# A change to a kernel

A Trainium2 kernel in raw Bass for eight cores. Each change is traced through the code before it is run; then its result is given, and at the end why.

## The inputs

From the reference program:

~~~python
D_MODEL = 1024
BATCH = 1
SEQ = 2048
DEPTH = 1
N_META = 16
GRID_W = 64
D_ATTN = D_MODEL // 2
N_HEADS = 8
N_KV_HEADS = 2
HEAD_DIM = D_ATTN // N_HEADS
KV_GROUP = N_HEADS // N_KV_HEADS
D_KV = N_KV_HEADS * HEAD_DIM
ROPE_AXIS_PAIRS = HEAD_DIM // 4
ROPE_THETA = 10000.0
Q_BLOCK = 128
D_POOL = D_MODEL // 2
POOL_WINDOWS = (2, 4, 8, 16)
N_POOL_GROUPS = len(POOL_WINDOWS)
POOL_GROUP = D_POOL // N_POOL_GROUPS
D_MIX = D_ATTN + D_POOL
D_IN = D_ATTN + 2 * D_KV + D_POOL
D_FF = -(-8 * D_MODEL // (3 * 256)) * 256
EPS = 1e-6
kernel_name = "hybrid_gqa_axialrope_multiscale_pool_swiglu"
_drawn_inputs = setup_inputs
def setup_inputs(seed: int = 0) -> dict:
    key = jax.random.key(seed)
    ks = jax.random.split(key, 14)
    f32 = jnp.float32
    def gain(k, shape):
        return 1.0 + 0.05 * jax.random.normal(k, shape, f32)
    return {
        "x": jax.random.normal(ks[0], (BATCH, SEQ, D_MODEL), f32),
        "meta_tokens": jax.random.normal(ks[1], (N_META, D_MODEL), f32),
        "norm_mix": gain(ks[2], (DEPTH, D_MODEL)),
        "w_in": jax.random.normal(ks[3], (DEPTH, D_MODEL, D_IN), f32) * D_MODEL ** -0.5,
        "q_norm": gain(ks[4], (DEPTH, HEAD_DIM)),
        "k_norm": gain(ks[5], (DEPTH, HEAD_DIM)),
        "attn_out_norm": gain(ks[6], (DEPTH, D_ATTN)),
        "w_pool": jax.random.normal(ks[7], (DEPTH, N_POOL_GROUPS, POOL_GROUP, POOL_GROUP), f32) * POOL_GROUP ** -0.5,
        "pool_scale": gain(ks[8], (DEPTH, D_POOL)),
        "w_out": jax.random.normal(ks[9], (DEPTH, D_MIX, D_MODEL), f32) * D_MIX ** -0.5,
        "norm_ffn": gain(ks[10], (DEPTH, D_MODEL)),
        "w_ffn_in": jax.random.normal(ks[11], (DEPTH, D_MODEL, 2 * D_FF), f32) * D_MODEL ** -0.5,
        "w_ffn_down": jax.random.normal(ks[12], (DEPTH, D_FF, D_MODEL), f32) * D_FF ** -0.5,
        "norm_final": gain(ks[13], (D_MODEL,)),
    }
def setup_inputs(seed=0):
    import zlib
    import numpy as np
    out = dict(_drawn_inputs(seed))
    spreads = {}
    factors = {}
    for name, (base, spread) in spreads.items():
        noise = np.random.default_rng([zlib.crc32(name.encode()), seed]).standard_normal(out[name].shape)
        drawn = base * np.exp(spread * noise) if base else spread * noise
        out[name] = __import__('jax').numpy.asarray(drawn.astype(out[name].dtype))
    for name, factor in factors.items():
        out[name] = (out[name] * factor).astype(out[name].dtype)
    return out
~~~

## The kernel

This version passes the check below. Parts that the changes do not touch are left out, as marked.

~~~python
# ... lines 1 to 4 stand in the diff
F32 = mybir.dt.float32
F32R = mybir.dt.float32r
ACT = mybir.ActivationFunctionType
ALU = mybir.AluOpType
AX = mybir.AxisListType
CORES = 8
P = 128
D = 1024
SEQ = 2048
META = 16
GRID_W = 64
HEADS, KV, HD = 8, 2, 64
HG = HEADS // KV
DA = HEADS * HD
DKV = KV * HD
DP = 512
GROUPS = 4
WINDOWS = (2, 4, 8, 16)
DFF = 2816
EPS = 1e-6
ROPE_THETA = 10000.0
L = META + SEQ
KT = D // P
OWN = SEQ // CORES
HALO = max(WINDOWS) // 2
EXT = META + 2 * HALO
XO = OWN + EXT
UW = OWN + 2 * HALO
CT = OWN // P
REST = CORES - 1
NT = SEQ // P
NKT = NT + 1
PAIRS = CORES + 1
FT = DFF // P
W_TILES = KT + 3 * FT
ROUNDED = 4
RAW = 8
def split_hi(act, hi, src, scale=1.0):
    return act.activation(hi, src, ACT.Copy, scale=scale)
# ... lines 44 to 49 left out
def project(nc, m, a, sem, sb):
    ident, ones, eps, ps = m.ident, m.ones, m.eps, m.ps
    X_RING, T_RING, W_RAW, W_RING, X_PAIRS, KV_RING = ROUNDED, 4, 8, 4, 4, 3
# ... lines 53 to 59 left out
    w_hi = [m.k_st[:, i // 2, SEQ // 2 + i % 2 * DA:SEQ // 2 + (i % 2 + 1) * DA] for i in range(W_RING)]
    w_lo = [m.v_lo[:, i // 2, 8 * (i % 2):8 * (i % 2) + 8].rearrange("p t n -> p (t n)") for i in range(W_RING)]
    o_room = m.o_sb[:].rearrange("p a n -> p (a n)")
    k_tok = o_room[:, 0:2 * CT * DKV].rearrange("p (s t g n) -> p s t g n", s=2, t=CT, g=KV)
    t2 = o_room[:, 2 * CT * DKV:3 * CT * DKV]
    x_hi = m.rounded[:].rearrange("p s (k n) -> p s k n", k=KT)
    x_tok = sb("x_tok", [P, T_RING, D])
    x_low = sb("x_lo", [P, X_RING, D], F32R)
    x_lo = x_low[:].rearrange("p s (k n) -> p s k n", k=KT)
    u_place = lambda x, k: x[:, (2 + k // 2) % X_RING, k % 2 * DP:(k % 2 + 1) * DP]
    wkv_hi = sb("wkv_hi", [P, KT, 2 * DKV], F32R)
    wkv_lo = sb("wkv_lo", [P, KT, 2 * DKV], F32R)
# ... lines 72 to 90 stand in the diff
    own_in = [sem(f"p_own_in{i}") for i in range(OWN_PARTS)]
    wkv_in = [sem(f"p_wkv_in{h}") for h in range(2)]
    x_in = [sem(f"p_x_in{j}") for j in range(X_PAIRS)]
# ... lines 94 to 100 left out
    u_used, u_copied, u_scaled = sem("p_u_used"), sem("p_u_copied"), sem("p_u_scaled")
    x_hi_done, x_lo_done = sem("p_x_hi_done"), sem("p_x_lo_done")
    ss_done, sd_done, rs_done = sem("p_ss_done"), sem("p_sd_done"), sem("p_rs_done")
# ... lines 104 to 117 stand in the diff
    def tiles(i):
        return (0, 1) if i == 0 else (NT,) if i == 1 else (CT * (i - 1), CT * (i - 1) + 1)
    def tiles_until(i):
        return sum(len(tiles(j)) for j in range(i + 1))
# ... lines 122 to 146 left out
        before, after = OWN + META, OWN + META + HALO
        return ((HALO, 0, OWN), (0, before, HALO), (HALO + OWN, after, HALO))
    def wait_u_low(eng, k):
        if k in U_POOL:
            eng.wait_ge(u_pool_lo, U_POOL.index(k) + 1)
        else:
            eng.wait_ge(u_lo_done, k + 1 - sum(c < k for c in U_POOL))
    def sync(sp):
        half = KT // 2
        def load_tokens(n):
            t, r = TILES[n], width(TILES[n])
            if n >= T_RING:
                sp.wait_ge(ss_done, n - T_RING + 1)
            sp.dma_start(x_tok[0:r, n % T_RING, :], a["x_tok"][t * P:t * P + r]).then_inc(tok_in[n % T_RING], 16)
        def load_x(c):
            if c in (2, 3):
                sp.wait_ge(w_lo_done, (c - 1) * W_RAW // 2)
            elif c >= X_PAIRS:
                sp.wait_ge(x_lo_done, CT * (c - X_PAIRS + 1))
            sp.dma_start(x_raw[:, slot_of(c)], a["x_rest"][c]).then_inc(x_in[slot_of(c)], 16)
        def load_u(h):
            sp.wait_ge(x_lo_done, CT * (4 + h))
            for k in range(half * h, half * (h + 1)):
                sp.dma_start(u_raw[:, k, :], a["w_qu"][KT + k]).then_inc(u_in[h], 16)
        sp.dma_start(g_in[:], a["norm_mix"]).then_inc(g_in_in, 16)
        for i, g in enumerate(("q_norm", "k_norm")):
            sp.dma_start(g_row[:, i * HD:(i + 1) * HD], a[g].unsqueeze(0)).then_inc(g_row_in, 16)
        for i in range(OWN_PARTS):
            sp.dma_start(part(m.x_own, i), part(a["x_own"], i)).then_inc(own_in[i], 16)
            for w in range(PART * i, PART * (i + 1)):
# ... lines 177 to 186 stand in the diff
        load_tokens(4)
        sp.dma_start(rope[:, FIRST + 1:], a["rope"][:, FIRST + 1:]).then_inc(rope_in[1], 16)
        for c in range(2, REST):
# ... lines 190 to 192 left out
        for n in range(2 * REST + 1, NKT):
# ... lines 194 to 196 left out
    def scalar(act, q_high, k_one_copy):
# ... lines 198 to 205 left out
        def split_u(k):
            act.wait_ge(u_in[2 * k // KT], 16 * KT // 2)
            act.wait_ge(kv_done, NKT - CT if k < KT // 2 else NKT)
            if k in U_POOL:
                act.wait_ge(u_gained, U_POOL.index(k) + 1)
                split_hi(act, u_place(m.rounded, k), u_raw[:, k, :]).then_inc(u_hi_done, 1)
            else:
                split_hi(act, u_place(m.rounded, k), u_raw[:, k, :], g_in[:, k:k + 1]).then_inc(u_hi_done, 1)
# ... lines 214 to 216 left out
        def split(t):
            c = x_pair(t)
            act.wait_ge(x_in[slot_of(c)], 16 * (c // X_PAIRS + 1))
            if t - X_RING >= CT:
                act.wait_ge(kv_done, TILES.index(t - X_RING) + 1)
            split_hi(act, hi_lo(t)[0], raw_tile(t)).then_inc(x_hi_done, 1)
        def square(n):
            r, x = width(TILES[n]), x_tok[:, n % T_RING, :]
            act.wait_ge(tok_in[n % T_RING], 16 * (n // T_RING + 1))
            act.activation(x[0:r], x[0:r], ACT.Square, accum_out=ss[0:r, n:n + 1]).then_inc(ss_done, 1)
        def deviations(i):
            n0, n1, r = tiles_until(i) - len(tiles(i)), tiles_until(i), width(tiles(i)[0])
            act.wait_ge(ss_done, n1)
            act.activation(sd[0:r, n0:n1], ss[0:r, n0:n1], ACT.Sqrt, scale=1.0 / D, bias=eps[0:r]).then_inc(sd_done, 1)
        def key_square(i):
            n, r = len(tiles(i)), rows(i)
# ... lines 233 to 244 stand in the diff
            split_hi(act, m.k_st[0:HD, :, keys(i)],
# ... lines 246 to 258 stand in the diff
            split_own(i)
            for w in range(PART * i, PART * (i + 1)):
# ... lines 261 to 283 stand in the diff
        for i in range(3, PAIRS):
# ... lines 285 to 292 stand in the diff
            square(2 * i - 1)
            head_norm(i - 1)
            if i == PAIRS - 1:
                split_u(2)
                split_u(3)
            square(2 * i)
# ... lines 299 to 304 stand in the diff
        key_square(PAIRS - 1)
        key_hi(PAIRS - 3)
        split_u(4)
        split_u(5)
        head_norm(PAIRS - 1)
        split_u(6)
        split_u(7)
        key_hi(PAIRS - 2)
        k_one_copy(0)
        key_hi(PAIRS - 1)
        k_one_copy(1)
        act.wait_ge(u_used, KT)
        for u0, c0, n in u_segments():
            act.copy(m.u_sb[:, :, u0:u0 + n], ps[:, U:U + GROUPS, c0:c0 + n]).then_inc(u_copied, 1)
    def vector(dve, chunk_maximum, tail_maximum):
        steps = [0]
        def link(ins):
            steps[0] += 1
            ins.then_inc(dve_step, 1)
            dve.wait_ge(dve_step, steps[0])
        def split_own(i):
            dve.wait_ge(xo_hi_done, i + 1)
            dve.tensor_tensor(part(xo_lo, i), part(m.x_own, i), part(xo_hi, i).bitcast(F32), ALU.subtract).then_inc(xo_lo_done, 1)
        def split_w(w):
            dve.wait_ge(w_hi_done, w + 1)
            dve.scalar_tensor_tensor(w_lo[w % W_RING], w_raw[:, w, :], g_in[:, w:w + 1], w_hi[w % W_RING].bitcast(F32),
                                     ALU.mult, ALU.subtract).then_inc(w_lo_done, 1)
        def split_u(k):
            dve.wait_ge(u_hi_done, k + 1)
            dve.scalar_tensor_tensor(u_place(x_low, k), u_raw[:, k, :], g_in[:, k:k + 1], u_place(m.rounded, k).bitcast(F32),
                                     ALU.mult, ALU.subtract).then_inc(u_lo_done, 1)
        def split_kv(k):
            dve.wait_ge(wkv_hi_done, k + 1)
            dve.scalar_tensor_tensor(wkv_lo[:, k, :], wkv_raw[:, k, :], g_in[:, k:k + 1], wkv_hi[:, k, :].bitcast(F32),
                                     ALU.mult, ALU.subtract).then_inc(wkv_lo_done, 1)
# ... lines 340 to 346 stand in the diff
            g = g_qk[:, which, :]
            dve.tensor_tensor(out[:, :, 0:HD], table[:, :, 0:HD], g.unsqueeze(1).broadcast_to([P, n, HD]), ALU.mult)
            halves = lambda x: x.rearrange("p t (b n) -> p t b n", b=2)
            turned = g.rearrange("p (b n) -> p b n", b=2)[:, ::-1, :].unsqueeze(1).broadcast_to([P, n, 2, HD // 2])
            link(dve.tensor_tensor(halves(out[:, :, HD:]), halves(table[:, :, HD:]), turned, ALU.mult))
        def turned(x):
            return x.rearrange("p h (b n) -> p h b n", b=2)[:, :, ::-1, :]
        def key_post(i):
            n, r, t0, n0 = len(tiles(i)), rows(i), tiles(i)[0], tiles_until(i) - len(tiles(i))
            both = ps[0:r, i % KV_RING, :].rearrange("p (t s g n) -> p t s g n", t=CT, s=2, g=KV)
            k, v = both[:, 0:n, 0], both[:, 0:n, 1]
# ... lines 358 to 370 stand in the diff
                dve.tensor_tensor(half(whole(t2)[:, j]), turned(k[:, j]), sin, ALU.mult)
            for j in range(n):
                last = dve.scalar_tensor_tensor(m.v_lo[0:r, :, t0 + j], v[:, j], rs[0:r, n0 + j:n0 + j + 1],
                                                m.v_hi[0:r, :, t0 + j, 0:HD].bitcast(F32), ALU.mult, ALU.subtract)
            link(last)
            link(dve.tensor_tensor(k, k, rope[0:r, n0:n0 + n, 0:HD].unsqueeze(2).broadcast_to([r, n, KV, HD]), ALU.mult))
            link(dve.tensor_tensor(k, k, whole(t2), ALU.add))
            dve.wait_ge(head_sd, i + 1)
            link(dve.reciprocal(rsh[0:r, 0:n], sdh[0:r, 0:n]))
            if i >= 2:
                dve.wait_ge(kt_done, i - 1)
            dve.tensor_tensor(k_tok[0:r, i % 2, 0:n], k, rsh[0:r, 0:n].unsqueeze(3).broadcast_to([r, n, KV, HD]),
                              ALU.mult).then_inc(k_post, 1)
        def key_lo(i):
            w = keys(i).stop - keys(i).start
# ... lines 386 to 409 stand in the diff
            split_own(i)
            for w in range(PART * i, PART * (i + 1)):
                split_w(w)
        for k in range(KT):
# ... lines 414 to 457 stand in the diff
        steps = [0]
        def split(t):
            pool.wait_ge(x_hi_done, t - CT + 1)
            hi, lo = hi_lo(t)
            pool.tensor_tensor(lo, raw_tile(t), hi.bitcast(F32), ALU.subtract).then_inc(x_lo_done, 1)
        def query_out(j):
# ... lines 464 to 466 left out
            for g in range(KV):
                for dup in range(2):
                    last = pool.tensor_tensor(m.q_raw[:, KV * j + g, :, dup * HD:(dup + 1) * HD],
                                              q_rot[:, j, g * HG * HD:(g + 1) * HG * HD].rearrange("p (h n) -> p h n", n=HD),
                                              rsq[:, j, g * HG:(g + 1) * HG].unsqueeze(2).broadcast_to([P, HG, HD]), ALU.mult)
            last.then_inc(q_post, 1)
        def gain_u(k):
            pool.wait_ge(u_in[2 * k // KT], 16 * KT // 2)
            pool.tensor_scalar(u_raw[:, k, :], u_raw[:, k, :], g_in[:, k:k + 1], None, ALU.mult).then_inc(u_gained, 1)
        def split_u(k):
            pool.wait_ge(u_hi_done, k + 1)
            pool.tensor_tensor(u_place(x_low, k), u_raw[:, k, :], u_place(m.rounded, k).bitcast(F32), ALU.subtract).then_inc(u_pool_lo, 1)
        for t in range(CT, NT):
            split(t)
            if t == CT + 3:
                pool.wait_ge(const_in, 16)
                pool.wait_ge(rs_done, 2)
                for n, o in enumerate((0, 1, NT)):
                    r = width(o)
                    pool.tensor_scalar(rs_diag[0:r, columns(o)], ident[0:r, 0:r], rs[0:r, n:n + 1], None, ALU.mult).then_inc(diag_done, 1)
# ... lines 487 to 490 left out
        for h in range(2):
            for k in U_POOL[2 * h:2 * h + 2]:
                gain_u(k)
            for k in U_POOL[2 * h:2 * h + 2]:
                split_u(k)
        pool.wait_ge(ss_done, NKT)
        pool.wait_ge(u_pool_lo, len(U_POOL))
# ... lines 498 to 503 stand in the diff
            pool.tensor_tensor(m.u_sb[:, :, u0:u0 + n], m.u_sb[:, :, u0:u0 + n],
                               rs_b[:, c0:c0 + n].unsqueeze(1).broadcast_to([P, GROUPS, n]), ALU.mult).then_inc(u_scaled, 1)
        pool.wait_ge(u_scaled, 3)
    def tensor(pe, turn_q, score_tail, first_chunk):
        def queries(k):
# ... lines 509 to 511 left out
            for j in range(CT):
                t = slice(j * P, (j + 1) * P)
                last = matmul3(pe, ps[:, Q + j, :], xo_hi[:, k, t], xo_lo[:, k, t], w_hi[k % W_RING], w_lo[k % W_RING],
                               k == 0, k == KT - 1)
            last.then_inc(w_used, 1)
        def pool_input(k):
            wait_u_low(pe, k)
            hi, lo = u_place(m.rounded, k), u_place(x_low, k)
            for f in range(GROUPS):
                c = slice(f * P, (f + 1) * P)
                last = matmul3(pe, ps[:, U + f, 0:XO], hi[:, c], lo[:, c], xo_hi[:, k, :], xo_lo[:, k, :], k == 0, k == KT - 1)
            last.then_inc(u_used, 1)
        def keys_values(i, j):
# ... lines 525 to 527 left out
            if i >= KV_RING and j == 0:
                pe.wait_ge(k_post, i - KV_RING + 1)
# ... lines 530 to 536 left out
        def turn_keys(i):
            r = rows(i)
            pe.wait_ge(k_post, i + 1)
            if i:
                pe.wait_ge(k_lo_done, i)
            else:
                pe.wait_ge(const_in, 16)
            for g in range(KV):
                for j in range(len(tiles(i))):
                    c0 = g * OWN + j * P
                    last = pe.transpose(ps[0:HD, KTURN, c0:c0 + r], k_tok[0:r, i % 2, j, g], ident[0:r, 0:r])
            last.then_inc(kt_done, 1)
        def spread_norms():
            pe.wait_ge(diag_done, 3)
            for t in (0, 1, NT):
# ... lines 552 to 558 stand in the diff
        pe.matmul(ps[:, KTURN, 0:2 * HD], ones[0:1, :], g_row, start=True, stop=True).then_inc(g_spread, 1)
        for k in range(KT):
            queries(k)
# ... lines 562 to 574 stand in the diff
            if i == TURN_AT:
                pe.wait_ge(q_post, CT)
                turn_q()
            if i == TAIL_AT:
                pe.wait_ge(k_lo_done, 2)
                score_tail()
        pe.wait_ge(m.chunk_max, 2)
        for k in range(3):
# ... lines 583 to 601 stand in the diff
    ROW = 2 * HD
    HALF = SEQ // 2
    CHUNKS = 2 * HG
    SCALE = HD ** -0.5
    RING, P_RING = 9, 7
# ... lines 607 to 616 stand in the diff
    STEPS = CT * KV
    VALUES, MISC = m.VALUES, 7
    HI = 4
    OUT_PAIRS = KT // 2
    POOL_OUT = (0, 1)
    TILE_AT = {t: w for w, t in enumerate(stream_order())}
# ... lines 623 to 626 left out
    ATTENTION, POOLING = 0, 1
    POOL_CUTS = (3, 4)
    LAST = GROUPS // 2
    with ExitStack() as ctx:
        sem = lambda n: ctx.enter_context(nc.semaphore(n))
        ident, ps, q_raw, eps, ones = m.ident, m.ps, m.q_raw, m.eps, m.ones
# ... lines 633 to 636 left out
        with ExitStack() as attention:
# ... lines 638 to 641 left out
            p_lo = sb("p_lo", [P, RING, W], F32R)
            q_lo = sb("q_lo", [HD + 1, KV, W], F32R)
            y_sb = sb("y_sb", [P, GROUPS, OWN])
            window_sums = [sb(f"window_sums{j}", [P, UW]) for j in range(2)]
            corr = sb("corr", [P, GROUPS, HALO])
            wp_raw = sb("wp_raw", [P, GROUPS, P])
# ... lines 648 to 678 left out
        const_in, windows, pooled = sem("a_const_in"), sem("a_windows"), sem("a_pooled")
# ... lines 680 to 688 left out
        pool_lo_done = sem("a_pool_lo_done")
# ... lines 690 to 716 left out
        def low(subtract, eng, s, kt):
            n, r = NKT * s + kt, rows(kt)
            eng.wait_ge(hi_done, n + 1)
            subtract(p_lo[0:r, n % RING, :], probs[0:r, n % P_RING, :], p_hi[0:r, n % RING, :].bitcast(F32),
                     ALU.subtract).then_inc(pool_lo_done if on_pool(n) else lo_done, 1)
        def wait_cut(eng, w):
            if w in POOL_CUTS:
                eng.wait_ge(pool_cut, POOL_CUTS.index(w) + 1)
# ... lines 725 to 734 left out
        def _(sp):
            def load_w(w):
                if w < 2 * OUT_PAIRS:
                    half = POOLING if w < OUT_PAIRS else ATTENTION
# ... lines 739 to 742 left out
                sp.dma_start(dst, src).then_inc(m.w_in[w % RAW], 16)
            first_sync(sp)
            for dst, src in ((m.g_mix, "mix_norm"), (m.g_ffn, "norm_ffn"), (m.g_final, "norm_final")):
                sp.dma_start(dst[:], a[src]).then_inc(m.gains_in, 16)
            sp.wait_ge(m.k_post, PAIRS)
            sp.wait_ge(m.u_used, KT)
            sp.dma_start(corr[:], a["corr"]).then_inc(const_in, 16)
            sp.dma_start(wp_raw[:], a["w_pool"].rearrange("g p n -> p g n")).then_inc(const_in, 16)
            sp.wait_ge(m.x_lo_done, NT - CT)
            for k in (KT - 2, KT - 1):
                m.wait_u_low(sp, k)
            for w in range(RAW):
                load_w(w)
            for w in range(RAW, W_TILES):
                wait_cut(sp, w - RAW)
                load_w(w)
            by_dve = [k for k in range(KT) if k not in POOL_OUT]
            for i, k in enumerate(by_dve):
# ... lines 761 to 763 left out
                sp.wait_ge(y_out_done, i + 1)
                sp.dma_start(a["out"][:, first:k + 1, :], y_out[:, first:k + 1, :]).then_inc(out_store, 16)
            for i, k in enumerate(POOL_OUT):
                sp.wait_ge(y_out_pool, i + 1)
                sp.dma_start(a["out"][:, k:k + 1, :], y_out[:, k:k + 1, :]).then_inc(out_store, 16)
            sp.wait_ge(out_store, 16 * (len(by_dve) // 2 + len(by_dve) % 2 + len(POOL_OUT)))
        @block.gpsimd
        def _(pool):
            def ones_row(g):
# ... lines 773 to 784 stand in the diff
                            pool.wait_ge(y_copied, 1)
                            pool.tensor_tensor(sq_y[:], y_sb[:], y_sb[:], ALU.mult).then_inc(sq_y_done, 1)
                        else:
                            pool.wait_ge(sq_y_done, i)
                            n = GROUPS >> i
                            pool.tensor_tensor(sq_y[:, 0:n], sq_y[:, 0:n], sq_y[:, n:2 * n], ALU.add).then_inc(sq_y_done, 1)
            for w in POOL_CUTS:
# ... lines 792 to 794 left out
                pool.tensor_tensor(w_lo[w % HI], m.w_raw[:, w % RAW, :], w_hi[w % HI].bitcast(F32), ALU.subtract).then_inc(pool_cut, 1)
            for b in range(OUT_PAIRS):
                pool.wait_ge(base_scaled, b + 1)
                pool.tensor_tensor(x2[:, pair(b), :], x2[:, pair(b), :], m.x_own[:, pair(b), 0:OWN], ALU.add).then_inc(base_done, 1)
            pool.wait_ge(sq2_done, 2)
            pool.tensor_tensor(sum_x2[:], sq_x2[:, 0, :], sq_x2[:, 1, :], ALU.add).then_inc(sum2_done, 1)
            pool.wait_ge(sq2_done, 3)
            pool.wait_ge(sum2_done, 1)
            pool.tensor_tensor(sum_x2[:], sum_x2[:], sq_x2[:, 0, :], ALU.add).then_inc(sum2_done, 1)
            pool.wait_ge(rs2_done, 1)
            for f in range(FT):
                pool.wait_ge(silu_done, f + 1)
                pool.tensor_tensor(silu[:, f % 2, :], silu[:, f % 2, :], rs2[:], ALU.mult).then_inc(scaled_done, 1)
            pool.wait_ge(out_scaled, len(POOL_OUT))
            pool.wait_ge(rsb3_copied, 1)
            for k in POOL_OUT:
                pool.tensor_tensor(y_out[:, k, :], y_out[:, k, :], rs3_b[:], ALU.mult).then_inc(y_out_pool, 1)
        @block.tensor
        def _(pe):
# ... lines 814 to 819 left out
            def score_chunk(x, g, c):
                h, half = c // 2, c % 2
# ... lines 822 to 837 left out
            def first_chunk(c):
                h, half, bank = c % HG, c // HG, FIRST_BANKS[c]
                if c == 0:
                    pe.wait_ge(q_hi_done, 1)
                if c == 1:
                    pe.wait_ge(tail_max, 1)
                if bank in FIRST_BANKS[:c]:
                    pe.wait_ge(chunk_max, max(i for i in range(c) if FIRST_BANKS[i] == bank) + 1)
                for b in range(2):
                    k0 = HALF * half + 512 * b
                    last = pe.matmul(ps[:, bank + b, :], q_hi[:, 0, h * P:(h + 1) * P], m.k_st[:, 0, k0:k0 + 512], start=True, stop=True)
                last.then_inc(chunk_done, 1)
# ... lines 850 to 854 left out
            def score(s, g, kt):
# ... lines 856 to 862 left out
                if kt >= 2 or s > 0:
                    pe.wait_ge(exp_done, NKT * s + kt - 1)
# ... lines 865 to 867 left out
            def values(s, g, kt):
                r = rows(kt)
                wait_low(pe, NKT * s + kt)
# ... lines 871 to 1000 left out
        def _(act):
# ... lines 1002 to 1004 left out
            def exp(s, g, kt):
# ... lines 1006 to 1009 left out
                act.activation(probs[0:r, n % P_RING, :], ps[0:r, 4 + (g + kt) % 2, :], ACT.Exp,
                               scale=SCALE).then_inc(exp_done, 1)
# ... lines 1012 to 1055 left out
            def mixer_norm(i):
                act.wait_ge(ss_mix_done if i == ATTENTION else y_summed, 1)
                act.activation(rs_mix[:, i, :], ps[:, MIX_SUMS, i * OWN:(i + 1) * OWN], ACT.Sqrt, scale=1.0 / DA,
                               bias=eps[:]).then_inc(sd_mix_done, 1)
# ... lines 1060 to 1122 left out
        def _(dve):
            def chunk_maximum(x, g, c):
                h, half = c // 2, c % 2
                dve.wait_ge(chunk_done, CHUNKS * x + c + 1)
                dve.tensor_reduce(mx[:, g, h, half:half + 1], ps[:, 2 * half:2 * half + 2, :].rearrange("p b n -> p (b n)"),
                                  AX.X, ALU.max).then_inc(chunk_max, 1)
# ... lines 1129 to 1186 left out
            def x2_low(d):
                dve.wait_ge(h_hi_done, d + 1)
                dve.scalar_tensor_tensor(h_lo[:, d, :], x2[:, d, :], g_ffn[:, d:d + 1], h_hi[:, d, :].bitcast(F32),
                                         ALU.mult, ALU.subtract).then_inc(h_lo_done, 1)
# ... lines 1191 to 1235 left out
            for b in range(OUT_PAIRS):
                dve.wait_ge(w_used, OUT_PAIRS + b + 1)
                dve.wait_ge(base_done, b + 1)
                dve.tensor_tensor(flat(x2, b), ps[:, WIDE + b, :], flat(x2, b), ALU.add).then_inc(x2_done, 1)
# ... lines 1240 to 1250 left out
            for f in range(FT):
                dve.wait_ge(w_used, TILE_AT["gate", f] + 1)
                dve.tensor_tensor(gate[:, f % 2, :], ps[:, f % 2, 0:OWN], rs2[:], ALU.mult).then_inc(gate_done, 1)
# ... lines 1254 to 1258 left out
                dve.tensor_tensor(gu[:, f % 2, :], silu[:, f % 2, :], ps[:, UP + f % 2, 0:OWN], ALU.mult).then_inc(gu_done, 1)
                split_w(TILE_AT["up", f] + HI)
                dve.wait_ge(gu_hi_done, f + 1)
                dve.tensor_tensor(gu_lo[:, f % 3, :], gu[:, f % 2, :], gu_hi[:, f % 3, :].bitcast(F32),
                                  ALU.subtract).then_inc(gu_lo_done, 1)
                if f:
                    split_w(TILE_AT["down", f - 1] + HI)
            for b in range(OUT_PAIRS):
                dve.wait_ge(down_done, b + 1)
                dve.tensor_tensor(flat(x2, b), ps[:, WIDE + b, :], flat(x2, b), ALU.add).then_inc(x3_done, 1)
# ... lines 1269 to 1271 left out
            for h in range(CT):
                dve.tensor_scalar(rs3_diag[:, tokens(h)], ident[:], rs3[:, h:h + 1], None, ALU.mult).then_inc(diag3_done, 1)
            dve.wait_ge(rsb3_done, CT)
            for k in range(KT):
# ... lines 1276 to 1291 stand in the diff
            have *= 2
            h = have // 2
            ahead = reach - have // 2
            lo, hi = a0 - ahead, b0 + ahead
            dst = sums[(have.bit_length() + g) % 2]
            before, behind = (1, 0) if have == 2 else (h // 2, h // 2)
            link(pool.tensor_tensor(dst[:, lo:hi], src[:, lo - before:hi - before], src[:, lo + behind:hi + behind], ALU.add))
            src = dst
# ... lines 1300 to 1309 stand in the diff
        if f < FT:
            order += [("gate", f), ("up", f)]
        if f:
            order.append(("down", f - 1))
    return order
def build(nc, a):
    m = Shared()
    with ExitStack() as ctx:
        sb = lambda n, s, d=F32: ctx.enter_context(nc.sbuf_tensor(n, s, d))
        sem = lambda n: ctx.enter_context(nc.semaphore(n))
        m.ident, m.ones, m.eps = sb("ident", [P, P]), sb("ones", [P, P]), sb("eps", [P, 1])
        m.ps = ctx.enter_context(nc.psum_tensor("ps", [P, 8, 512], F32))
        m.VALUES = 6
        m.g_mix, m.g_ffn, m.g_final = sb("g_mix", [P, KT]), sb("g_ffn", [P, KT]), sb("g_final", [P, KT])
        m.gains_in, m.chunk_max = sem("gains_in"), sem("chunk_max")
        m.consts_set, m.v_ones_set, m.u_ready = sem("consts_set"), sem("v_ones_set"), sem("u_ready")
        m.w_in = [sem(f"w_in{j}") for j in range(RAW)]
        m.q_hi = sb("q_hi", [P, KV, HG * P], F32R)
        m.mx, m.mx_all = sb("mx", [P, KV, HG, 3]), sb("mx_all", [P, HG])
        m.x_own = sb("x_own", [P, KT, XO])
        m.w_raw = sb("ws_raw", [P, RAW, D])
        m.o_sb = sb("o_sb", [P, GROUPS, OWN])
        m.rounded = sb("rounded", [P, ROUNDED, D], F32R)
        m.d_hi, m.d_lo = (m.rounded[:, i, :].rearrange("p (g n) -> p g n", g=GROUPS) for i in range(2))
        m.y_hi, m.y_lo = m.d_hi, m.d_lo
        m.wp_hi, m.wp_lo = (m.rounded[:, 2, i * DP:(i + 1) * DP].rearrange("p (g n) -> p g n", g=GROUPS) for i in range(2))
        with ExitStack() as kv:
            kvb = lambda n, s, d=F32: kv.enter_context(nc.sbuf_tensor(n, s, d))
            m.k_st = kvb("k_st", [P, KV, L], F32R)
            m.v_hi = kvb("v_hi", [P, KV, NKT, 2 * HD], F32R)
            m.v_lo = kvb("v_lo", [P, KV, NKT, HD], F32R)
            m.q_raw = kvb("q_raw", [P, CT * KV, HG, 2 * HD + 1])
            with ExitStack() as early:
                m.u_sb = early.enter_context(nc.sbuf_tensor("u_sb", [P, GROUPS, UW], F32))
            m.w_over_u = kvb("w_over_u", [P, GROUPS * UW], F32R)
            encode(nc, m, a)
def rope_table():
# ... lines 1347 to 1355 left out
    cos, sin = np.cos(ang), np.sin(ang)
    table = np.stack([cos, cos, -sin, sin], 1)
    return table.reshape(L, 2 * HD).astype(f32)
def core_tables(core):
    table = rope_table()
    order = [(core + i) % CORES for i in range(CORES)]
    rope = np.zeros((NKT, P, 2 * HD), np.float32)
    rope[:NT] = np.concatenate([table[c * OWN:(c + 1) * OWN] for c in order]).reshape(NT, P, 2 * HD)
    rope[NT, :META] = table[SEQ:]
    rope = np.concatenate([rope[:CT], rope[NT:], rope[CT:NT]])
    corr = np.ones((P, GROUPS, HALO), np.float32)
# ... lines 1367 to 1371 left out
def kernel(x, meta_tokens, norm_mix, w_in, q_norm, k_norm, attn_out_norm, w_pool, pool_scale, w_out,
# ... lines 1373 to 1379 left out
    turned = lambda t: np.ascontiguousarray(t.T.reshape(KT, P, -1).transpose(1, 0, 2))
# ... lines 1381 to 1395 left out
    for core in range(CORES):
        rope, corr = core_tables(core)
# ... lines 1398 to 1409 left out
~~~

## The check

Each version is built for the chip and then run in the instruction-level simulator with its race detector on. The run must end, and the outputs must be finite and agree with the reference within bounds. A version can fail by a data race, a semaphore race, a deadlock, NaN or inf, wrong values, a read of memory that it has not written, or a refusal by the build. The simulator fills memory that was never written with NaN and refuses most reads of bytes that still belong to an earlier tile. The race detector takes semaphore waits and drains, with what follows from them, as order. Queue order serves between TensorE's matmuls and transposes, except in the row-tile case below; on another engine it does not order a compute instruction's write after an earlier compute instruction's read, whatever the distance. It also counts as data races, when nothing orders them, two engines on one PSUM bank and 32-partition quadrant, reads included; two matmuls from different row tiles of one tiling mode into one bank and quadrant; and two Pool instructions in which different Q7 cores both read or both write the same 16 partitions, the cores being counted from each operand's start partition. A wait on an engine's compute instruction covers its earlier compute instructions. Most reads of SBUF or PSUM bytes last written under another tensor's name are refused, padding included.

## Change 1, to the kernel above

~~~diff
--- before.py
+++ after.py
@@ -1,4 +1,5 @@
 from contextlib import ExitStack
+from functools import partial
 import numpy as np
 import concourse.bass as bass
 import concourse.mybir as mybir
@@ -72,19 +73,18 @@
     xo_hi = sb("xo_hi", [P, KT, XO], F32R)
     xo_lo = sb("xo_lo", [P, KT, XO], F32R)
     q_rot = sb("q_rot", [P, CT, DA])
-    q_other = sb("q_other", [P, DA])
-    q_sq = sb("q_sq", [P, DA])
+    q_other = o_room[:, 0:DA]
+    q_sq = sb("q_sq", [P, CT, HEADS, HD + 1])
     rope = sb("rope", [P, NKT, 2 * HD])
     rope_q = sb("rope_q", [P, CT, 2 * HD])
     g_in = sb("g_in", [P, KT])
     g_qk = sb("g_qk", [P, 2, HD])
-    k_sq = sb("k_sq", [P, CT, KV, HD])
-    ss, sd, rs, css = sb("ss", [P, NKT]), sb("sd", [P, NKT]), sb("rs", [P, NKT]), sb("css", [P, NKT])
+    k_sq = sb("k_sq", [P, CT, KV, HD + 1])
+    ss, sd, rs = sb("ss", [P, NKT]), sb("sd", [P, NKT]), sb("rs", [P, NKT])
     ssh, sdh, rsh = sb("ssh", [P, CT, KV]), sb("sdh", [P, CT, KV]), sb("rsh", [P, CT, KV])
     ssq, sdq, rsq = sb("ssq", [P, CT, HEADS]), sb("sdq", [P, CT, HEADS]), sb("rsq", [P, CT, HEADS])
-    eps2 = sb("eps2", [P, 1])
     rs_diag = sb("rs_diag", [P, XO])
-    rs_b = q_sq[:, 0:XO]
+    rs_b = q_rot[:].rearrange("p j n -> p (j n)")[:, 0:XO]
     g_row = rs_diag[0:1, 0:2 * HD]
     g_in_in, g_row_in, g_spread, const_in = sem("p_g_in_in"), sem("p_g_row_in"), sem("p_g_spread"), sem("p_const_in")
     rope_in = [sem(f"p_rope_in{j}") for j in range(2)]
@@ -104,14 +104,16 @@
     kv_done = sem("p_kv_done")
     k_sq_done, ssh_done, head_sd, k_post = sem("p_k_sq_done"), sem("p_ssh_done"), sem("p_head_sd"), sem("p_k_post")
     kt_done, k_hi_done, k_lo_done = sem("p_kt_done"), sem("p_k_hi_done"), sem("p_k_lo_done")
-    q_added = sem("p_q_added")
+    q_rotated, v_hi_done = sem("p_q_rotated"), sem("p_v_hi_done")
+    q_eps_done = sem("p_q_eps_done")
     q_sq_done, q_ssh_done, q_head_sd, q_turn_done, q_post = (sem("p_q_sq_done"), sem("p_q_ssh_done"), sem("p_q_head_sd"),
                                                              sem("p_q_turn_done"), sem("p_q_post"))
     diag_done, rsb_done, rsb_copied = sem("p_diag_done"), sem("p_rsb_done"), sem("p_rsb_copied")
     dve_step, pool_step = sem("p_dve_step"), sem("p_pool_step")
     KTURN, NORMS, Q, U = 3, 4, 5, 4
     NORMS_AT, TURN_AT, TAIL_AT = 4, 5, 6
-    U_POOL = (1, 3, 5)
+    U_POOL = (0, 1, 3, 5)
+    V_ACT = PAIRS - 2
     ORDER = (0, CORES, *range(1, CORES))
     TILES = (0, 1, NT, *range(CT, NT))
     FIRST = 2
@@ -177,10 +179,10 @@
                 sp.dma_start(w_raw[:, w, :], a["w_qu"][w]).then_inc(w_in[w], 16)
         for h in range(2):
             sp.dma_start(wkv_raw[:, h * half:(h + 1) * half, :], a["w_kv"][:, h * half:(h + 1) * half, :]).then_inc(wkv_in[h], 16)
+        sp.dma_start(rope[:, 0:FIRST + 1], a["rope"][:, 0:FIRST + 1]).then_inc(rope_in[0], 16)
         load_x(0)
         for n in range(FIRST + 1):
             load_tokens(n)
-        sp.dma_start(rope[:, 0:FIRST + 1], a["rope"][:, 0:FIRST + 1]).then_inc(rope_in[0], 16)
         sp.dma_start(ident[:], a["ident"]).then_inc(const_in, 16)
         load_x(1)
         load_tokens(3)
@@ -233,12 +235,21 @@
             act.wait_ge(kv_done, tiles_until(i))
             if i:
                 act.wait_ge(ssh_done, i)
-            k = ps[0:r, i % KV_RING, :].rearrange("p (t s g n) -> p t s g n", t=CT, s=2, g=KV)[:, 0:n, 0]
-            act.activation(k_sq[0:r, 0:n], k, ACT.Square).then_inc(k_sq_done, 1)
+            n0 = tiles_until(i) - n
+            both = ps[0:r, i % KV_RING, :].rearrange("p (t s g n) -> p t s g n", t=CT, s=2, g=KV)
+            if i >= V_ACT:
+                act.wait_ge(rs_done, i + 1)
+                for j in range(n):
+                    act.activation(m.v_hi[0:r, :, tiles(i)[j], 0:HD], both[:, j, 1], ACT.Copy,
+                                   scale=rs[0:r, n0 + j:n0 + j + 1]).then_inc(v_hi_done, 1)
+            act.wait_ge(sd_done, i + 1)
+            act.activation(k_sq[0:r, 0:n, :, HD:], sd[0:r, n0:n0 + n].unsqueeze(2).unsqueeze(3).broadcast_to([r, n, KV, 1]),
+                           ACT.Square, scale=(HD * EPS) ** 0.5)
+            act.activation(k_sq[0:r, 0:n, :, 0:HD], both[:, 0:n, 0], ACT.Square).then_inc(k_sq_done, 1)
         def head_norm(i):
             n, r = len(tiles(i)), rows(i)
             act.wait_ge(ssh_done, i + 1)
-            act.activation(sdh[0:r, 0:n], ssh[0:r, 0:n], ACT.Sqrt, scale=1.0 / HD, bias=eps2[0:r]).then_inc(head_sd, 1)
+            act.activation(sdh[0:r, 0:n], ssh[0:r, 0:n], ACT.Sqrt, scale=1.0 / HD).then_inc(head_sd, 1)
         def key_hi(i):
             w = keys(i).stop - keys(i).start
             act.wait_ge(kt_done, i + 1)
@@ -246,13 +257,15 @@
                      ps[0:HD, KTURN, :].rearrange("p (g n) -> p g n", g=KV)[:, :, 0:w]).then_inc(k_hi_done, 1)
         def query_square(j):
             act.wait_ge(w_used, KT)
-            if j:
-                act.wait_ge(q_ssh_done, j)
-            act.activation(q_sq[:], ps[:, Q + j, :], ACT.Square).then_inc(q_sq_done, 1)
+            act.activation(q_sq[:, j, :, 0:HD], ps[:, Q + j, :].rearrange("p (h n) -> p h n", n=HD), ACT.Square).then_inc(q_sq_done, 1)
+        def query_eps():
+            act.wait_ge(sd_done, 1)
+            act.activation(q_sq[:, :, :, HD:], sd[:, 0:CT].unsqueeze(2).unsqueeze(3).broadcast_to([P, CT, HEADS, 1]), ACT.Square,
+                           scale=(HD * EPS) ** 0.5).then_inc(q_eps_done, 1)
         def query_norm(j):
             act.wait_ge(q_ssh_done, j + 1)
-            act.activation(sdq[:, j], ssq[:, j], ACT.Sqrt, scale=1.0 / HD, bias=eps2[:]).then_inc(q_head_sd, 1)
-        act.wait_ge(m.consts_set, 3)
+            act.activation(sdq[:, j], ssq[:, j], ACT.Sqrt, scale=1.0 / HD).then_inc(q_head_sd, 1)
+        act.wait_ge(m.consts_set, 2)
         act.activation(sd[:, 0:1], eps[:], ACT.Sqrt)
         act.wait_ge(g_in_in, 16)
         for i in range(OWN_PARTS):
@@ -261,23 +274,22 @@
                 split_w(w)
         for k in range(KT):
             split_kv(k)
+        query_square(0)
+        query_square(1)
         split(CT)
         split(CT + 1)
         square(0)
         square(1)
         deviations(0)
+        query_eps()
         key_square(0)
         square(2)
         deviations(1)
+        split(CT + 2)
+        split(CT + 3)
         head_norm(0)
         key_square(1)
-        query_square(0)
-        split(CT + 2)
-        split(CT + 3)
         head_norm(1)
-        query_square(1)
-        query_norm(0)
-        query_norm(1)
         square(3)
         square(4)
         deviations(2)
@@ -285,8 +297,12 @@
             key_square(i - 1)
             if i + 1 < PAIRS:
                 split(tiles(i + 1)[0])
+            key_hi(i - 3)
+            if i + 1 < PAIRS:
                 split(tiles(i + 1)[1])
-            key_hi(i - 3)
+            if i == 3:
+                query_norm(0)
+                query_norm(1)
             if i == PAIRS - 1:
                 split_u(0)
                 split_u(1)
@@ -299,6 +315,7 @@
             deviations(i)
             if i == NORMS_AT + 1:
                 act.wait_ge(rsb_done, 1)
+                act.wait_ge(q_post, CT)
                 act.copy(rs_b, ps[:, NORMS, 0:XO]).then_inc(rsb_copied, 1)
             if i == TURN_AT + 1:
                 q_high()
@@ -340,7 +357,6 @@
         def norms(i):
             n0, n1, r = tiles_until(i) - len(tiles(i)), tiles_until(i), width(tiles(i)[0])
             dve.wait_ge(sd_done, i + 1)
-            dve.tensor_scalar(css[0:r, n0:n1], ss[0:r, n0:n1], HD * EPS / D, None, ALU.mult)
             dve.reciprocal(rs[0:r, n0:n1], sd[0:r, n0:n1]).then_inc(rs_done, 1)
         def gains(out, table, which):
             n = table.shape[1]
@@ -358,13 +374,13 @@
             whole = lambda x: x[0:r, 0:n * DKV].rearrange("p (t g n) -> p t g n", t=n, g=KV)
             dve.wait_ge(rs_done, i + 1)
             dve.wait_ge(k_sq_done, i + 1)
-            link(dve.tensor_reduce(ssh[0:r, 0:n], k_sq[0:r, 0:n], AX.X, ALU.add))
-            for j in range(n):
-                last = dve.tensor_scalar(ssh[0:r, j], ssh[0:r, j], css[0:r, n0 + j:n0 + j + 1], None, ALU.add)
-            last.then_inc(ssh_done, 1)
-            for j in range(n):
-                last = dve.tensor_scalar(m.v_hi[0:r, :, t0 + j, 0:HD], v[:, j], rs[0:r, n0 + j:n0 + j + 1], None, ALU.mult)
-            link(last)
+            dve.tensor_reduce(ssh[0:r, 0:n], k_sq[0:r, 0:n], AX.X, ALU.add).then_inc(ssh_done, 1)
+            if i < V_ACT:
+                for j in range(n):
+                    last = dve.tensor_scalar(m.v_hi[0:r, :, t0 + j, 0:HD], v[:, j], rs[0:r, n0 + j:n0 + j + 1], None, ALU.mult)
+                link(last)
+            else:
+                dve.wait_ge(v_hi_done, CT * (i - V_ACT + 1))
             for j in range(n):
                 half = lambda x: x.rearrange("p g (b n) -> p g b n", b=2)
                 sin = rope[0:r, n0 + j, HD:].rearrange("p (b n) -> p b n", b=2).unsqueeze(1).broadcast_to([r, KV, 2, HD // 2])
@@ -386,24 +402,23 @@
             dve.wait_ge(k_hi_done, i + 1)
             dve.tensor_tensor(m.k_st[HD:P, :, keys(i)], ps[0:HD, KTURN, :].rearrange("p (g n) -> p g n", g=KV)[:, :, 0:w],
                               m.k_st[0:HD, :, keys(i)].bitcast(F32), ALU.subtract).then_inc(k_lo_done, 1)
-        def query_post(j):
+        def query_rotate(j):
             q = ps[:, Q + j, :].rearrange("p (h n) -> p h n", n=HD)
             whole = lambda x: x.rearrange("p (h n) -> p h n", n=HD)
             half = lambda x: whole(x).rearrange("p h (b n) -> p h b n", b=2)
             dve.wait_ge(q_sq_done, j + 1)
-            link(dve.tensor_reduce(ssq[:, j], whole(q_sq[:]), AX.X, ALU.add))
-            dve.tensor_scalar(ssq[:, j], ssq[:, j], css[:, j:j + 1], None, ALU.add).then_inc(q_ssh_done, 1)
             sin = rope_q[:, j, HD:].rearrange("p (b n) -> p b n", b=2).unsqueeze(1).broadcast_to([P, HEADS, 2, HD // 2])
-            link(dve.tensor_tensor(half(q_other[:]), turned(q), sin, ALU.mult))
+            link(dve.tensor_tensor(half(q_other), turned(q), sin, ALU.mult))
             link(dve.tensor_tensor(q, q, rope_q[:, j, 0:HD].unsqueeze(1).broadcast_to([P, HEADS, HD]), ALU.mult))
-            dve.tensor_tensor(whole(q_rot[:, j]), q, whole(q_other[:]), ALU.add).then_inc(q_added, 1)
+            link(dve.tensor_tensor(whole(q_rot[:, j]), q, whole(q_other), ALU.add))
+        def query_sums(j):
+            dve.wait_ge(q_eps_done, 1)
+            dve.tensor_reduce(ssq[:, j], q_sq[:, j], AX.X, ALU.add).then_inc(q_ssh_done, 1)
         def query_reciprocal(j):
-            dve.wait_ge(q_added, j + 1)
             dve.wait_ge(q_head_sd, j + 1)
             dve.reciprocal(rsq[:, j], sdq[:, j]).then_inc(q_turn_done, 1)
         dve.memset(eps[:], EPS).then_inc(m.consts_set, 1)
         dve.memset(ones[:], 1.0).then_inc(m.consts_set, 1)
-        dve.memset(eps2[:], EPS * EPS).then_inc(m.consts_set, 1)
         dve.memset(m.v_hi[:, :, :, HD:].bitcast(F32), 1.0).then_inc(m.v_ones_set, 1)
         dve.wait_ge(g_in_in, 16)
         for i in range(OWN_PARTS):
@@ -414,44 +429,41 @@
             split_kv(k)
         dve.wait_ge(g_spread, 1)
         link(dve.tensor_copy(g_qk[:], ps[:, KTURN, 0:2 * HD].rearrange("p (i n) -> p i n", i=2)))
-        norms(0)
-        norms(1)
         dve.wait_ge(rope_in[0], 16)
         gains(rope_q[:], rope[:, 0:CT], 0)
         gains(rope[:, 0:FIRST + 1], rope[:, 0:FIRST + 1], 1)
+        query_rotate(0)
+        query_rotate(1)
+        norms(0)
         key_post(0)
+        norms(1)
         key_post(1)
-        query_post(0)
-        query_post(1)
-        query_reciprocal(0)
-        query_reciprocal(1)
+        query_sums(0)
+        query_sums(1)
         dve.wait_ge(rope_in[1], 16)
         gains(rope[:, FIRST + 1:], rope[:, FIRST + 1:], 1)
         for i in range(3, PAIRS):
-            if i >= PAIRS - 2:
-                key_lo(i - 3)
-            if i == PAIRS - 1:
-                split_u(0)
+            norms(i - 1)
+            key_post(i - 1)
+            key_lo(i - 3)
+            if i == 3:
+                query_reciprocal(0)
+                query_reciprocal(1)
             if i == TAIL_AT + 1:
                 tail_maximum()
-            norms(i - 1)
-            key_post(i - 1)
-            if i < PAIRS - 2:
-                key_lo(i - 3)
-            if i == PAIRS - 2:
-                chunk_maximum(0)
-                chunk_maximum(1)
+        chunk_maximum(0)
+        chunk_maximum(1)
+        norms(PAIRS - 1)
         split_u(2)
         key_lo(PAIRS - 3)
-        norms(PAIRS - 1)
         key_post(PAIRS - 1)
+        key_lo(PAIRS - 2)
+        split_u(4)
+        key_lo(PAIRS - 1)
         chunk_maximum(2)
-        split_u(4)
-        key_lo(PAIRS - 2)
+        split_u(6)
+        split_u(7)
         chunk_maximum(3)
-        split_u(6)
-        key_lo(PAIRS - 1)
-        split_u(7)
         for c in range(HG, 2 * HG):
             chunk_maximum(c)
     def gpsimd(pool, ones_row):
@@ -498,6 +510,7 @@
         ones_row(0)
         pool.wait_ge(u_used, KT)
         ones_row(1)
+    def scale_pooling(pool):
         pool.wait_ge(rsb_copied, 1)
         pool.wait_ge(u_copied, 3)
         for u0, c0, n in u_segments():
@@ -552,7 +565,7 @@
                 r = width(t)
                 last = pe.matmul(ps[:, NORMS, columns(t)], ones[0:r, :], rs_diag[0:r, columns(t)], start=True, stop=True)
             last.then_inc(rsb_done, 1)
-        pe.wait_ge(m.consts_set, 3)
+        pe.wait_ge(m.consts_set, 2)
         for _ in range(WARM):
             pe.matmul(ps[:, NORMS, 0:P], ones[:], ones[:], start=True, stop=True)
         pe.wait_ge(g_row_in, 16 * 2)
@@ -562,13 +575,11 @@
         for i in range(PAIRS):
             for j in range(len(tiles(i))):
                 keys_values(i, j)
-                if i == 3 and j == 0:
-                    turn_keys(0)
-                if i == PAIRS - 2 and j == 0:
-                    pe.wait_ge(k_lo_done, 5)
-                    first_chunk(0)
-                    first_chunk(1)
-            if i >= 3:
+            if i == PAIRS - 2:
+                pe.wait_ge(k_lo_done, 5)
+                first_chunk(0)
+                first_chunk(1)
+            if i >= 2:
                 turn_keys(i - 2)
             if i == NORMS_AT:
                 spread_norms()
@@ -583,19 +594,19 @@
             pool_input(k)
         turn_keys(PAIRS - 2)
         pool_input(3)
-        pe.wait_ge(k_post, PAIRS)
+        turn_keys(PAIRS - 1)
+        pool_input(4)
         first_chunk(2)
-        pool_input(4)
+        pool_input(5)
+        pe.wait_ge(k_lo_done, PAIRS)
         first_chunk(3)
-        pool_input(5)
-        turn_keys(PAIRS - 1)
         pool_input(6)
-        pe.wait_ge(k_lo_done, PAIRS)
         for c in range(HG, 2 * HG):
             first_chunk(c)
         pool_input(7)
     m.k_post, m.kv_done, m.u_used, m.x_lo_done, m.u_copied = k_post, kv_done, u_used, x_lo_done, u_copied
     m.wait_u_low, m.k_hi_done, m.k_lo_done = wait_u_low, k_hi_done, k_lo_done
+    m.scale_pooling = scale_pooling
     m.project = (sync, scalar, vector, gpsimd, tensor)
 def encode(nc, m, a):
     W = HG * P
@@ -607,10 +618,11 @@
     LAG = 5
     CHUNK_AT = (1, 3, 4, 6, 7, 9, 10, 12)
     TAIL_AT, Q2_AT = 8, 15
-    FIRST_BANKS = (4, 6, 0, 0, 2, 0, 2, 0)
-    FIRST_MAX, K_ONE_PARTS, K_ONE_AT = 2, (0, 7 * OWN, L), 8
+    FIRST_BANKS = (4, 6, 0, 2, 0, 2, 0, 2)
+    FIRST_MAX, K_ONE_PARTS, K_ONE_AT = 0, (0, 7 * OWN, L), 8
     OUT_AT, LAST_OUT_AT = (14, 16), (13, 15)
-    POOL_FROM = 8
+    POOL_FROM = 4
+    WINDOWS_AT = ((0, 8), (0, 14), (1, 4), (1, 10), (2, 4), (2, 10), (2, 14))
     POOL_AT = (0, 2, 5, 7, 9, 11, 13, 15)
     FIRST_AT = 10
     MAP_AT, Y_COPY_AT, Y_HI_AT, Y_SQ_AT = 1, 2, (5, 7, 9, 11), (4, 7, 10)
@@ -773,12 +785,13 @@
                 pool.memset(k_one[HD:HD + 1, g].bitcast(F32), 1.0).then_inc(ones_set, 1)
                 pool.wait_ge(ones_set, g + 1)
             first_gpsimd(pool, ones_row)
-            pooling_windows(pool, m, window_sums, corr, wp_raw, const_in, windows)
-            pool.sem_inc(pooled, 1)
+            parts = pooling_windows(pool, m, window_sums, corr, wp_raw, const_in, windows, pooled)
             for s in range(STEPS):
                 for kt in range(NKT):
                     if on_pool(NKT * s + kt):
                         low(pool.tensor_tensor, pool, s, kt)
+                    if (s, kt) in WINDOWS_AT:
+                        parts[WINDOWS_AT.index((s, kt))]()
                     if s == STEPS - 1 and kt in Y_SQ_AT:
                         i = Y_SQ_AT.index(kt)
                         if i == 0:
@@ -1276,16 +1289,17 @@
                 if k not in POOL_OUT:
                     dve.scalar_tensor_tensor(y_out[:, k, :], x2[:, k, :], g_final[:, k:k + 1], ps[:, OUT_NORMS, 0:OWN], ALU.mult,
                                              ALU.mult).then_inc(y_out_done, 1)
-def pooling_windows(pool, m, sums, corr, wp_raw, const_in, chain):
+def pooling_windows(pool, m, sums, corr, wp_raw, const_in, chain, pooled):
     u = m.u_sb
     n = [0]
     def link(ins):
         n[0] += 1
         ins.then_inc(chain, 1)
         pool.wait_ge(chain, n[0])
-    pool.wait_ge(const_in, 32)
     a0, b0 = HALO, HALO + OWN
-    for g, w in enumerate(WINDOWS):
+    def group(g, w):
+        if g == 0:
+            pool.wait_ge(const_in, 32)
         src, have = u[:, g, :], 1
         reach = w // 2
         while have < w:
@@ -1300,10 +1314,14 @@
         link(pool.tensor_scalar(src[:, a0:b0], src[:, a0:b0], 1.0 / w, 1.0, ALU.mult, ALU.mult))
         link(pool.tensor_tensor(src[:, b0 - HALO:b0], src[:, b0 - HALO:b0], corr[:, g, :], ALU.mult))
         link(pool.tensor_tensor(u[:, g, a0:b0], src[:, a0:b0], u[:, g, a0:b0], ALU.subtract))
-    link(pool.tensor_copy(m.d_hi, u[:, :, a0:b0]))
-    link(pool.tensor_tensor(m.d_lo, u[:, :, a0:b0], m.d_hi.bitcast(F32), ALU.subtract))
-    link(pool.tensor_copy(m.wp_hi, wp_raw[:]))
-    link(pool.tensor_tensor(m.wp_lo, wp_raw[:], m.wp_hi.bitcast(F32), ALU.subtract))
+    def split_channels():
+        link(pool.tensor_copy(m.d_hi, u[:, :, a0:b0]))
+        link(pool.tensor_tensor(m.d_lo, u[:, :, a0:b0], m.d_hi.bitcast(F32), ALU.subtract))
+    def split_weights():
+        link(pool.tensor_copy(m.wp_hi, wp_raw[:]))
+        link(pool.tensor_tensor(m.wp_lo, wp_raw[:], m.wp_hi.bitcast(F32), ALU.subtract))
+        pool.sem_inc(pooled, 1)
+    return (lambda: m.scale_pooling(pool), *(partial(group, g, w) for g, w in enumerate(WINDOWS)), split_channels, split_weights)
 def stream_order():
     order = [("out", d) for d in range(KT)]
     for f in range(FT + 1):
~~~

### Trace

1. Hunks in order.
- Import of `partial`.
- `q_other` becomes `o_room[:, 0:DA]`. `q_sq` and `k_sq` gain column HD. `css` and `eps2` go. `rs_b` moves from `q_sq` to `q_rot`.
- Semaphores: `q_added` goes; `q_rotated`, `v_hi_done`, `q_eps_done` come. `U_POOL` is (0,1,3,5); `V_ACT` is 7.
- Sync: the first rope load moves earlier.
- ACT: `key_square` writes epsilon columns and, for pairs 7 and 8, `v_hi`. `query_eps` is new; calls are reordered. The `rs_b` copy also waits `q_post`.
- DVE: `css` adds go, the query work is split in two, and `key_lo`, `norms`, `split_u` are reordered.
- Pool: scaling of `u_sb` becomes `scale_pooling`, run later.
- PE: `turn_keys` runs one pair earlier; first chunks are reordered.
- encode: `FIRST_BANKS`, `FIRST_MAX`, `POOL_FROM`, `WINDOWS_AT`; `pooling_windows` returns seven parts.

2. Is the epsilon arithmetic unchanged? Before: sum/64 + EPS·ss/D + EPS². Now the extra column is `Square` of sd·sqrt(HD·EPS) = 64·EPS·(ss/D + EPS), and after `scale=1.0 / HD` it gives EPS·ss/D + EPS². The values match. `sd` is written by `deviations(i)`, and `act.wait_ge(sd_done, i + 1)` precedes each read. `query_sums` waits `q_eps_done` 1, and `query_rotate(j)` already waited `q_sq_done` j+1. All 65 columns are therefore written before the reduce.

3. Can `k_sq` be overwritten too soon? `key_square(i)` waits `ssh_done` i, which the reduce that reads `k_sq` now raises. Its final Square raises `k_sq_done`, and that covers the epsilon write before it.

4. `q_other` shares floats 0..511 of `o_sb` with `k_tok`. Both rotations run on DVE before `key_post(0)`, and each ends in a linked add that reads `q_other`. `link` waits, so the `k_tok` write follows the read; the tensor name is the same, `o_sb`.

5. `v_hi` on ACT, pair 7: `rs_done` ≥ 8 comes from `norms(7)`, issued on DVE at i=8 before `key_post(7)`. Two increments give `v_hi_done` 2, and DVE waits 2·(7−7+1)=2. Pair 8 gives 4. DVE touches KV bank 7%3=1 or 8%3=2 only after those waits and after `k_sq_done` i+1, which ACT's last read of the bank raises, so ACT and DVE do not meet there. `norms(8)` precedes `key_post(8)`; it waits `sd_done` 9 and stands behind `chunk_maximum(0)` and `(1)`, whose chunks PE supplies at i=7. No cycle.

6. PE and keys. First trip: `turn_keys(0)` at i=2 waits `k_post` 1; `key_post(2)` then waits `kt_done` 1. Middle: at i=6 `turn_keys(4)` waits `k_post` 5 and `k_lo_done` 4, both raised by DVE trips 5 and 6. At i=7 `first_chunk(0)` waits `k_lo_done` 5, from `key_lo(4)` on DVE trip 7, which needs `key_hi(4)`, fed by `turn_keys(4)`. Last: `turn_keys(8)` waits `k_post` 9 and `k_lo_done` 8; DVE does `key_post(8)`, then `key_lo(7)`. This drains.

7. Banks. `first_chunk(2)` writes 0 and 1 after `turn_keys(8)` waited `k_post` 9. `first_chunk(3)` writes 2 and 3, where 3 is `KTURN`; `pe.wait_ge(k_lo_done, PAIRS)` precedes it. Chunk 4 on bank 0 waits `chunk_max` 3, chunk 5 on bank 2 waits 4. The use of `FIRST_MAX` is left out.

8. `U_POOL` with k=0. `wait_u_low` for k=2,4,6,7 asks `u_lo_done` 1,2,3,4; DVE splits 2,4,6,7 in that order. Pool gains 0 and 1, splits them behind `u_hi_done` 1 and 2, then gains 3 and 5. ACT's `split_u(0)` waits `u_gained` 1. Nothing is circular.

9. `rs_b` is now the first 288 floats of `q_rot`. Does a query still need them? `act.wait_ge(q_post, CT)` holds the copy until Pool has read `q_rot`. The calls of `query_out` stand in left-out lines, so the new wait's place against Pool's split loop cannot be fully traced.

10. How long must `rs_b` live? Before, Pool read it directly after `ones_row(1)`. Now `parts[0]` runs at (s, kt) = (0, 8), after Pool's lows of step 0. `low` waits `hi_done`, hence attention scores and exponentials already ran. Are project's bytes still its own then?

11. Sizes per partition. Project, in printed order: `x_tok` 16384, `x_low` 16384, `wkv_hi` and `wkv_lo` 8192 each, `xo_hi` and `xo_lo` 9216 each. That puts `q_rot` at 67584 and `rs_b` at 67584..68736, if nothing is allocated before `x_tok`. Attention uses `k_one` (2·2064 floats, 16512), `probs` 7·2048=14336, `p_hi` 9·2048=18432, then `p_lo` 18432, which ends at 67712. `q_lo` follows at 67712..71808, then `y_sb`.

12. Do the two sets share space? The persistent tensors take roughly 126 KiB, project over 80 and attention over 75; the Trainium skill's SBUF page gives about 208 KiB usable on trn2. They cannot all stand side by side. The waits agree with shared bytes: `corr` and `wp_raw` load only after `k_post` and `u_used`, and `ones_row(1)` waits `u_used`, fitting `k_one`'s last 128 bytes over `x_low`. The allocation lines of `k_one`, `probs` and `p_hi` are left out, so the offsets are inferred.

13. On that layout the old `rs_b`, at 73728, lay in `y_sb`, written late. The new one lies under `q_lo[:, 0, 0:256]`, with 128 bytes under `p_lo` slot 8. `q_lo` belongs to the score operands and must be filled before step 0's scores. Pool waits on results of those scores, so its `rs_b` read follows the overwrite. No wait holds attention's writes until `u_scaled`.

14. Remaining: `const_in` 32 moves into group 0. Group parts run in order, `pool.sem_inc(pooled, 1)` follows the last linked instruction, and seven `WINDOWS_AT` entries meet seven parts. Part 0 still waits `u_scaled` 3.

15. Weighing: the counts, banks and key chain close. The open place is the deferred read of `rs_b`, whose bytes, by the inferred layout, attention has rewritten under another name. The read is ordered after the write, so a refused read is expected rather than a race. The hidden allocations leave real doubt. Forecast: a read of another tensor's bytes in `scale_pooling`.

Verdict before the run: it reads memory that it has not written, or goes out of bounds (chance of passing: 40 in 100).

### Result

The version failed with a data race.

~~~text
RaceCondition: Single-core race (core 0)
READ(q_rot) without proper synchronization with prior op WRITE(p_lo) which is Pool instruction #43, but this READ is only synchronized with Pool instructions through #40.
Prior Instruction I-359 :  PL TensorTensor wait:S[a_hi_done]>=9 out=[dt.float32r@p_lo_set+4096:[[4608, 128], [1, 512]]] in=[dt.float32@probs_set+512:[[3584, 128], [1, 512]], dt.float32@p_hi_set+4096:[[4608, 128], [1, 512]]] op=AluOpType.subtract  update:S[a_pool_lo_done]++1
Current Instruction I-362 :  PL TensorTensor wait:S[p_u_copied]>=3 out=[dt.float32@u_sb_set+8:[[1088, 128], [272, 4], [1, 256]]] in=[dt.float32@u_sb_set+8:[[1088, 128], [272, 4], [1, 256]], dt.float32@q_rot_set:[[1024, 128], [0, 4], [1, 256]]] op=AluOpType.mult  update:S[p_u_scaled]++1
~~~

## Trying a fix

Steps 10 to 13 found it: I-362, the deferred scaling, reads `rs_b` in `q_rot` after Pool's I-359, #43, wrote `p_lo` slot 8; #40 bounds the ordering. `rs_b` needs bytes untouched until then: floats 512 to 799 of `q_sq`, likely under late-written `y_sb`.

~~~diff
--- before.py
+++ after.py
@@ -85,5 +85,5 @@
     ssq, sdq, rsq = sb("ssq", [P, CT, HEADS]), sb("sdq", [P, CT, HEADS]), sb("rsq", [P, CT, HEADS])
     rs_diag = sb("rs_diag", [P, XO])
-    rs_b = q_rot[:].rearrange("p j n -> p (j n)")[:, 0:XO]
+    rs_b = q_sq[:].rearrange("p j h n -> p (j h n)")[:, DA:DA + XO]
     g_row = rs_diag[0:1, 0:2 * HD]
     g_in_in, g_row_in, g_spread, const_in = sem("p_g_in_in"), sem("p_g_row_in"), sem("p_g_spread"), sem("p_const_in")
~~~

By the inferred layout `rs_b` covers 73728 to 74880, inside `y_sb` at 71808 to 75904, away from `p_lo` and `q_lo`. ACT has waited `q_ssh_done` 2 in `query_norm(1)` before the copy, so the reduces have read `q_sq`. Nothing is added to the space. The risks are a left-out early use of `y_sb` bytes and a second fault in the delayed window parts; both seem less likely than a pass. Chance of passing: 77 in 100.

The patched version passed the check.

The run confirms that the reported race is gone and no other fault shows; the patched version was not run on a chip. It does not confirm the layout, which the try guessed at from left-out allocation lines. The patch cures the fault and keeps the deferral. The ACT wait for `q_post` stays, though `q_sq` does not need it. Scaling straight after `ones_row(1)` again would give up the deferral.

## Why change 1 failed

The deciding rule comes from the message: a Pool read needs a wait or an explicit drain that covers the earlier Pool write of the same bytes. The waits on `rsb_copied` and `u_copied` do not cover a write by `low`. Before change 1 the scaling ran right after `ones_row(1)`, before any `low`.

A chip would likely be harmed (not run): each core takes its Pool instructions in order and writes the same partitions it then reads, so low parts would replace the first 32 norms (128 bytes, by the inferred layout) whichever wait is added. By the same layout and step 13's order, the fill of `q_lo` would replace the other 256 norms on the partitions that it writes. The fault is thus that the bytes are reused before the deferred read, and a wait before that read would only order it after the loss.

The trace in hindsight. Steps 10 to 13 reached the cause: the late call, the overlay, even the 128 bytes under slot 8. Step 15 went wrong: "The read is ordered after the write, so a refused read is expected rather than a race." Step 13 had argued only about `q_lo`, through the scores, and the conclusion was stretched to every overwrite.

The `p_lo` write was never taken by itself. `low` on Pool ends in `.then_inc(pool_lo_done if on_pool(n) else lo_done, 1)`, and no wait at the head of `scale_pooling` counts that increment. The two calls stand next to each other in the loop, so an overlapping Pool write there has only queue order before the read. The body of `on_pool` is left out, so its value at 8 could only be suspected.

Step 13 also held the hint for a repair: the old `rs_b` lay in `y_sb`, written late. The patched version puts `rs_b` at that same inferred offset, 73728, and passes with the late call kept.

Step 12's persistent total is too high: the tensors printed in `build` come to about 124 KiB, or about 120 if `w_over_u` takes the bytes that `u_sb` gives up when `early` closes. That changes nothing. Two phrases are too broad: in step 1 only `turn_keys(0)` moves one pair earlier in the loop, and in step 10 part 0 follows only those lows of step 0 up to kt = 8.

To carry over. When a read is moved into a later phase whose tensors reuse its buffer's bytes, check each writer of the later phase on those bytes separately, the reader's own queue included: it has to be ordered after the moved read. A wait that puts the read after such a write removes the race report but not the loss of the value. An order proved for one overlapping tensor does not carry to the next.
